# A change to a kernel

A Trainium2 kernel in raw Bass. Each change is traced through the code before it is run; then its result is given, and at the end why.

## The inputs

From the reference program:

~~~python
D_MODEL = 1024
BATCH = 1
SEQ = 512
DEPTH = 1
GRID_W = 64
CTX_LEN = 256
MIX_WIDTH = D_MODEL
HG_WIDTH = MIX_WIDTH // 2
HG_HEADS = 4
HG_KDIM = 128
HG_KEYS = HG_HEADS * HG_KDIM
HG_VDIM = HG_WIDTH // HG_HEADS
SC_WIDTH = MIX_WIDTH - HG_WIDTH
CONV_W = 3
CHUNK = 32
N_EXPERTS = 16
EC_CAPACITY = 2
EXPERT_DFF = 2 * D_MODEL
N_MOD = 6
EPS = 1e-6
IN_COLS = 3 * HG_KEYS + 2 * HG_WIDTH + 3 * SC_WIDTH
PLE_DIM = 256
NSA_HEADS = 8
NSA_GROUPS = 2
NSA_HPG = NSA_HEADS // NSA_GROUPS
HEAD_DIM = 64
CMP_LEN = 32
CMP_STRIDE = 16
CMP_HIDDEN = 256
SEL_LEN = 64
SEL_TOP = 16
WINDOW = 512
Q_BLOCK = 128
FORCE_SCORE = 1e4
CONV_CH = 512
CONV_WIDTH = 31
D_FF = 2816
FFN_CONV_WIDTH = 3
NEG = -1e30
NSA_Q = NSA_HEADS * HEAD_DIM
NSA_KV = 3 * 2 * NSA_GROUPS * HEAD_DIM
NSA_GATE = 3 * NSA_HEADS
CONV_IN = 2 * CONV_CH
MERGE = 2 * D_MODEL
N_IN = NSA_Q + NSA_KV + NSA_GATE + CONV_IN + MERGE
_drawn_inputs = setup_inputs
def setup_inputs(seed=0):
    out = dict(first_inputs(seed))
    for name, value in second_inputs(seed + 1).items():
        if name != "x":
            out[name + "_2"] = value
    return out
def setup_inputs(seed=0):
    import zlib
    import numpy as np
    out = dict(_drawn_inputs(seed))
    spreads = {}
    factors = {'ctx': 7.592,
     'c_ctx': 8.0,
     'norm_mix': 4.583,
     'norm_ffn': 7.118,
     'hg_norm': 8.0,
     'g_mix_2': 2.791,
     'cmp_pos_k_2': 24.063,
     'cmp_pos_v_2': 22.939,
     'conv_b_2': 4.027,
     'conv_ln_g_2': 2.899,
     'conv_ln_b_2': 8.0,
     'b_conv_out_2': 4.956,
     'ffn_conv_b_2': 4.112,
     'g_ple_2': 27.463}
    for name, (base, spread) in spreads.items():
        noise = np.random.default_rng([zlib.crc32(name.encode()), seed]).standard_normal(out[name].shape)
        drawn = base * np.exp(spread * noise) if base else spread * noise
        out[name] = jnp.asarray(drawn.astype(out[name].dtype))
    for name, factor in factors.items():
        out[name] = (out[name] * factor).astype(out[name].dtype)
    return out
~~~

## The kernel

This version passes the check below. Parts that the changes do not touch are left out, as marked.

~~~python
from contextlib import ExitStack
import concourse.bass as bass
from concourse import mybir
F32 = mybir.dt.float32
F32R = mybir.dt.float32r
I32 = mybir.dt.int32
ALU = mybir.AluOpType
ACT = mybir.ActivationFunctionType
AX = mybir.AxisListType
P = 128
T = 512
D = 1024
# ... lines 13 to 19 stand in the diff
    "pe_pre", "pe_ada", "pe_proj", "pe_scores", "pe_scan", "pe_inter", "pe_fill", "pe_mix", "pe_route", "pe_gather",
    "pe_up", "pe_down", "pe_comb", "pe_sq", "pe_z", "pe_cmp", "pe_att", "pe_val", "pe_mrg", "pe_ffn", "pe_ple", "pe_fin",
    "consts", "stage0", "cp0", "acc", "a_pre", "v_pre", "adatmp", "adaT", "uh", "hx", "ul_v",
    "a_proj", "v_proj", "a_gla", "v_gla", "state", "a_fill", "v_fill", "g_y",
    "a_mix", "v_mix", "xt", "sq", "sqs", "wsq", "a_route", "v_route", "v_gather", "a_up", "v_up", "hT", "ys",
# ... lines 25 to 33 left out
def build_program(nc, I, out):
    ctx = ExitStack()
    with ctx:
        s = {n: ctx.enter_context(nc.semaphore("s_" + n)) for n in DMA_SEMS + SEMS}
        at, bank_of, count = {}, {}, {}
        def up(ins, name, *key):
            ins.then_inc(s[name], 1)
            count[name] = at[(name, *key)] = at[name] = count.get(name, 0) + 1
        def so_far(name):
            return count.get(name, 0)
        def val(name, *key):
            return at.get((name, *key) if key else name, 1) if counting else at[(name, *key) if key else name]
        NW = 53200
        M = 24832
# ... lines 48 to 53 left out
        low, high = lay("low", 0, M, F32), lay("high", M, NW - M, F32)
        banks = [ctx.enter_context(nc.psum_tensor(f"bank{i}", [P, 512], F32)) for i in range(8)]
        cursor = [0]
        rounded, full = {}, {}
        def mem(n, at_=None):
            if at_ is None:
                at_ = cursor[0]
                cursor[0] += n
            assert at_ + n <= NW, (at_, n)
            assert at_ + n <= M or at_ >= M
            return low[:, at_:at_ + n] if at_ < M else high[:, at_ - M:at_ - M + n]
# ... lines 65 to 72 left out
        def v3(ap, a):
            return ap.rearrange("p (a b) -> p a b", a=a)
# ... lines 75 to 78 left out
        ident = mem(128)
        onesD = mem(128)
        onesC = mem(128)
        ones256 = mem(256)
        epst = mem(1)
# ... lines 84 to 92 left out
        small = mem(600)
# ... lines 94 to 97 left out
        XT_AT = cursor[0]
        mem(8 * T)
        XT = v3(own(8 * T, XT_AT), 8)
# ... lines 101 to 129 left out
        sq1 = [mem(512, M + 6144), mem(512, M + 6656)]
# ... lines 131 to 149 left out
        sq2 = [mem(512, M + 24704), mem(512, M + 25216)]
        sum2, wsum2 = mem(512, M + 25728), mem(512, M + 26240)
# ... lines 152 to 181 left out
        st = [small[:, 24 * i:24 * i + 24] for i in range(4)]
# ... lines 183 to 190 left out
        V2H, V2L = v3(memR(4096, M + 8192), 8), v3(memR(4096, M + 13440), 8)
        sq3 = [mem(512, M + 26112), mem(512, M + 26624)]
        rstd3 = mem(512, M + 25600)
        scaled_up = {"fg": mem(512, M + 26112), "fv": mem(512, M + 26624)}
        GF = [mem(512, M + a_) for a_ in (*range(0, 8192, 512), 12288, 12800, 17536, 18048, 18560, 19456)]
        fg = [mem(512, M + 19456 + 512 * i) for i in range(2)]
        fv = [mem(512, M + 20480 + 512 * i) for i in range(2)]
# ... lines 198 to 207 stand in the diff
            fill_at[tile] += n
            assert fill_at[tile] <= 128
            (rows1 if tile else rows0).append((stage[r0:r0 + n, tile, :], src))
            col[name] = PT[:, tile, r0:r0 + n]
        R = "(r c) -> r c"
# ... lines 213 to 223 left out
        lrows("conv_b", I["conv_b_2"][0].rearrange(R, c=P), 4, 2)
        lrows("ln_g", I["conv_ln_g_2"][0].rearrange(R, c=P), 4, 2)
        lrows("ln_b", I["conv_ln_b_2"][0].rearrange(R, c=P), 4, 2)
        lrows("b_co", I["b_conv_out_2"][0].rearrange(R, c=P), 8, 2)
        lrows("fcw2", I["ffn_conv_w_2"][0][2:3, :].rearrange("k (r c) -> (k r) c", c=P), 44, 3)
# ... lines 229 to 235 stand in the diff
            def parts(slot):
                dst = slot[:, 0:8 * n].rearrange("p (k n) -> p k n", k=8)
                return [(dst, w[:, c0:c0 + n].rearrange("(k p) n -> p k n", p=P))]
# ... lines 239 to 244 left out
        def rows(w, r0, nk):
# ... lines 246 to 280 left out
        ZF, VI, ZB, QC, GC, GATEC, VC_, GATEB, WO = range(9)
# ... lines 282 to 289 left out
        CG, CV, KV, KVG, Q2, CK1, WO2, GA1, GB1, CO2, WO3 = (N1 + i for i in (0, 1, 2, 3, 4, 5, 7, 8, 10, 12, 13))
# ... lines 291 to 294 left out
        PLE = len(chunks)
        chunks += [(pleparts, 2048, True)]
        PG = len(chunks)
# ... lines 298 to 312 left out
        PH, PL = (v3(memR(1024, slot_at[2 * pair[PLE] + i] + 2048), 2) for i in range(2))
# ... lines 314 to 316 left out
        def a_divide(a, c, pieces=range(4)):
            for i in pieces:
                if c in (ZF, CG):
                    a.wait_ge(s[f"{'zf' if c == ZF else 'cg'}{i}"], 16)
# ... lines 321 to 334 left out
        ada_at = [M + 18432, slot_at[3], M + 14336, slot_at[2]]
        ada_order = (2, 0, 3, 1)
        early = [own(4096, a_) for a_ in ada_at]
# ... lines 338 to 344 stand in the diff
            i = 4 * d + h
            return lb[:, i:i + 1], oml[:, i:i + 1], noml[:, i:i + 1]
        NSQ = [0, 8, 24, 32, 40, 48]
        off = [0, 128, 384, 768]
        offk = [0, 512, 896, 1152]
        def sync(sp):
            def load_chunk(c):
                for i, (dst, src) in enumerate(chunks[c][0](whole(c))):
                    sp.dma_start(dst, src).then_inc(s[{ZF: f"zf{i}", CG: f"cg{i}"}.get(c, f"w{pair[c]}")], 16)
# ... lines 354 to 356 left out
            for dst, src in rows0:
                sp.dma_start(dst, src).then_inc(s["rows0"], 16)
# ... lines 359 to 366 left out
            sp.dma_start(ctok, I["ctx"][0].rearrange("(t p) d -> p t d", p=P)).then_inc(s["ctx"], 16)
            for dst, src in rows1:
                sp.dma_start(dst, src).then_inc(s["rows"], 16)
# ... lines 370 to 374 left out
            ):
                sp.dma_start(dst, src).then_inc(s["small"], 16)
# ... lines 377 to 443 left out
                            sp.dma_start(moe_slot[NTH[n - 1 + e_] % NSLOT][:, c0:c1], src[:, c0:c1]).then_inc(s[f"{name}{e_}"], 16)
            for c in range(N1, NC_):
                if c < N1 + 2:
# ... lines 447 to 462 stand in the diff
            return ("pe_down", p, r - 8) if r >= 8 else ("pe_up", p, r // 4, r % 4)
        def freed(c):
            fixed = {ZF: ("pe_proj", "cgate", 0, 1), VI: ("pe_proj", "vctx", 1), ZB: ("pe_proj", "sigb", 3),
                     QC: ("pe_proj", "q", 3), GC: ("pe_proj", "gtok", 3), GATEC: ("pe_fill", "c", 3),
                     VC_: ("pe_fill", "v", 3), GATEB: ("pe_fill", "b", 3), WO: ("pe_mix", "res", 3),
                     WO + 1: ("pe_mix", "res", 7), CG: ("pe_z", "cg"), CV: ("pe_z", "ci", 3), KV: ("pe_z", "ct", 0),
# ... lines 469 to 476 stand in the diff
                return ("pe_ffn", "fv", 2 * (c - UP) + 1)
            h, i = divmod(c - DN, 3)
            return ("pe_ffn", "dn", h, KD[i][0] + KD[i][1] - 1)
        def tensor(pe):
# ... lines 481 to 485 left out
            def take(key, *reader):
                b = turn["order"][turn["i"] % len(turn["order"])]
                turn["i"] += 1
                after(b)
                free[b], bank_of[key] = reader, b
                return banks[b]
            def claim(b, key, *reader):
                after(b)
                free[b], bank_of[key] = reader, b
                return banks[b]
            def hold(key, *reader):
                o = take(key, *reader)
                i_ = turn["i"] % len(turn["order"])
                turn["order"] = [x_ for x_ in turn["order"][i_:] + turn["order"][:i_] if x_ != bank_of[key]]
                turn["i"] = 0
                return o
            def let_go(key):
                i_ = turn["i"] % len(turn["order"])
                turn["order"] = turn["order"][i_:] + turn["order"][:i_] + [bank_of[key]]
                turn["i"] = 0
            def weights(c, k, nk):
                q = ((k + 1) * 4 - 1) // nk
                for i in (q - 1, q):
                    if i >= 0 and (c, i) not in ready:
                        ready.add((c, i))
                        pe.wait_ge(s["lo_v"], val("lo_v", c, i))
            def three(o, wh, wl, xh, xl, first, last):
                pe.matmul(o, wh, xh, start=first, stop=False)
                pe.matmul(o, wl, xh, start=False, stop=False)
                return pe.matmul(o, wh, xl, start=False, stop=last)
            def tiles(c, nk):
                n = chunks[c][1] // nk
                return (z[:, 0:nk * n].rearrange("p (k n) -> p k n", k=nk) for z in (high_part(c), low_part(c)))
            def turn_blocks(o, blocks):
                for n, b in enumerate(blocks):
                    k, m = b.shape[0], b.shape[1]
                    ins = pe.transpose(o[:, m * n:m * n + m] if k == P else o[:, k * n:k * n + k], b, ident[0:k, 0:k])
                return ins
            def project(o, c, j, xh, xl, nk=8, m=128, ks=None):
                wh, wl = tiles(c, nk)
                z = slice(128 * j, 128 * j + m)
                for k in ks or range(nk):
                    weights(c, k, nk)
                    ins = three(o, wh[:, k, z], wl[:, k, z], xh[:, k, :], xl[:, k, :], k == 0, k == nk - 1)
                return ins
            def project_tokens(o, c, t, xh, xl):
                wh, wl = tiles(c, 8)
                z = slice(128 * t, 128 * t + 128)
                for k in range(8):
                    weights(c, k, 8)
                    ins = three(o[:, 0:512], xh[:, k, z], xl[:, k, z], wh[:, k, :], wl[:, k, :], k == 0, k == 7)
                return ins
            pe.wait_ge(s["rows0"], 16 * len(rows0))
            pe.wait_ge(s["consts"], val("consts", "ident"))
            o = take(("pt",), "v_pre", "pt")
            up(pe.transpose(o[:, 0:128], stage[:, 0, :], ident), "pe_pre", "pt")
            def ada_columns(c, *bs):
                key = ("ada", c)
# ... lines 544 to 573 left out
            def ctx_gate(c, d):
                wh, wl = tiles(c, 8)
# ... lines 576 to 599 left out
            wh, wl = tiles(ZF, 8)
# ... lines 601 to 621 left out
            pe.wait_ge(s["rows"], 16 * len(rows1))
# ... lines 623 to 652 left out
            def conv(which, j):
                c, reader = VC_, ("v_fill", "u", j)
                o = take(("cv", which, j), *reader)
                up(project(o[:, :], c, j, UH, UL), "pe_fill", which, j)
            def conv_half(which, j, half):
                c, reader = (GATEB, ("v_fill", "yb", j)) if which == "b" else (GATEC, ("a_fill", "c", j))
# ... lines 659 to 663 left out
            def gla(d):
                K = gK[d]
                pe.wait_ge(s["v_gla"], val("v_gla", "gates", d))
# ... lines 667 to 676 left out
                for t in range(4):
# ... lines 678 to 683 left out
                    for h in range(4):
                        ins = pe.matmul(banks[t][:, 128 * h:128 * h + 128], scT[t % 2][:, 128 * h:128 * h + 128],
                                        vtok[:, t, 128 * h:128 * h + 128], start=d == 0 and h == 0, stop=False,
                                        skip_group_check=True)
# ... lines 688 to 923 left out
            def u2_ready(gen, k):
                pe.wait_ge(s["u2h"], val("u2h", gen, k))
                pe.wait_ge(s["u2l_v"], val("u2l_v", gen, k))
            def four(c, os_, gen, xh, xl, between=()):
                wh, wl = tiles(c, 8)
                for k in range(8):
                    weights(c, k, 8)
                    if gen:
                        u2_ready(gen, k)
                    else:
                        pe.wait_ge(s["v_mrg"], val("v_mrg", "ml", k))
                    for j in range(4):
                        z = slice(128 * j, 128 * j + 128)
                        ins = three(os_[j][:, :], wh[:, k, z], wl[:, k, z], xh[:, k, :], xl[:, k, :], k == 0, k == 7)
                    if k == 2:
                        for f_, *arg in between:
                            f_(*arg)
                return ins
# ... lines 942 to 961 left out
            for j in range(4):
                if j == 1:
                    for name, row in (("rr", 0), ("r1", 32)):
                        o = take((name,), "a_fin1", name)
                        pe.wait_ge(s["a_fin1"], val("a_fin1", "root"))
# ... lines 967 to 975 left out
            def columns(c, c0, m, i):
                o = take(("ct", i), "a_z", "ct", i)
                wh, wl = tiles(c, 8)
# ... lines 979 to 1023 left out
            def hidden_rows():
                o = claim(0, ("cm",), "a_cmp", "rows")
                pe.wait_ge(s["w1"], landed[CK1 + 1])
# ... lines 1027 to 1032 left out
            def hidden_turned():
                o = claim(1, ("cmT",), "a_cmp", "hid")
                pe.wait_ge(s["a_cmp"], val("a_cmp", "rows"))
# ... lines 1036 to 1062 left out
            def turned(un, g):
                Pb = scored_at(un)
                pe.wait_ge(s["g_att"], val("g_att", un, g, 3))
                for n, kts in enumerate(([0], [1], [2, 3])):
                    reader = "turned_v" if n == 1 else "turned_a"
# ... lines 1068 to 1080 left out
            def values(un):
# ... lines 1082 to 1088 left out
                for kt in range(4):
                    n = min(kt, 2)
                    reader = "turned_v" if n == 1 else "turned_a"
                    for g in range(2):
                        pe.wait_ge(s[reader], val(reader, un, g, n))
# ... lines 1094 to 1122 left out
            for d in range(8):
                wh, wl = tiles(WO2, 4)
# ... lines 1125 to 1149 left out
            for d in range(8):
                wh, wl = tiles(CO2, 4)
# ... lines 1152 to 1162 left out
            os_ = [take(("fg" if j < 2 else "fv", j % 2), "v_ffn", "sfg" if j < 2 else "sfv", j % 2) for j in range(4)]
            up(four(UP, os_, 3, V2H, V2L, ((square_sum, 3, "a_ffn", "ln"),)), "pe_ffn", "fv", 1)
            for c in range(1, 11):
                for j in range(2):
                    t = 2 * c + j
# ... lines 1168 to 1173 stand in the diff
                    c = DN + 3 * h + i
                    wh, wl = tiles(c, nk)
                    for k in range(nk):
                        kk = k0 + k
                        n = 22 * h + kk
                        xh, xl = gh[n % 4]
                        weights(c, k, nk)
                        pe.wait_ge(s["gl_v"], val("gl_v", n))
                        for j in range(4):
# ... lines 1183 to 1231 stand in the diff
            def copy(o, i):
                return a.activation(o, i, ACT.Copy)
            def ada_tmp(c):
                n = ada_order.index(c)
                a.wait_ge(s["pe_ada"], val("pe_ada", c))
                if n > 1:
                    a.wait_ge(s["pe_ada"], val("pe_ada", "T", ada_order[n - 2]))
# ... lines 1239 to 1245 stand in the diff
                    name, key_ = ("sqs", (g, max(1, k - 2))) if g in SUMMED else ("pe_sq", done[g][k - 2])
                    a.wait_ge(s[name], val(name, *key_))
                up(a.activation(bufs[k % 2], XT[:, d, :], ACT.Square, scale=gain), "sq", g, d, which)
                done[g].append((g, d, which))
            def inverse_root(o, g, name):
                a.wait_ge(s["pe_sq"], val("pe_sq", g, 7, 0))
                up(a.activation(o, bank("st", g)[:, :], ACT.Ln, bias=epst), name, "ln")
                a.wait_ge(s[name], val(name, "ln"))
                up(a.activation(o, o, ACT.Exp, scale=-0.5), name, "rstd")
# ... lines 1255 to 1266 left out
            for t in range(4):
# ... lines 1268 to 1271 left out
                a.wait_ge(s["pe_pre"], val("pe_pre", "xt", t, 0))
# ... lines 1273 to 1283 left out
            a.wait_ge(s["ctx"], 16)
            a.wait_ge(s["pe_pre"], val("pe_pre", "xt", 3, 1))
# ... lines 1286 to 1296 left out
            def ctx_gate(d):
# ... lines 1298 to 1304 left out
                a.wait_ge(s["a_proj"], val("a_proj", "cg", d, 1))
# ... lines 1306 to 1312 left out
            def gates(d):
# ... lines 1314 to 1336 left out
            a.wait_ge(s["pe_proj"], val("pe_proj", "zf"))
# ... lines 1338 to 1423 left out
            for t in range(4):
                for half in range(2):
                    a.wait_ge(s["pe_route"], val("pe_route", "h2", t, half))
                    o = H2[:, t, 512 * half:512 * half + 512].rearrange("p (k r c) -> p k r c", k=2, r=2)
                    up(a.activation(o, bank("h2", t, half).rearrange("p (k c r) -> p k r c", k=2, r=2), ACT.Copy,
                                    scale=rtok[:, t:t + 1]), "a_route", "h2", t, half)
# ... lines 1430 to 1450 left out
            for d in range(8):
                a.wait_ge(s["xt"], val("xt", "moe", 7, d))
# ... lines 1453 to 1459 left out
            a.wait_ge(s["pe_sq"], val("pe_sq", 2, 7, 0))
            up(a.activation(roots, bank("st", 2)[0:64, :], ACT.Ln, bias=eps12), "a_fin1", "ln")
            a.wait_ge(s["a_fin1"], val("a_fin1", "ln"))
# ... lines 1463 to 1523 left out
            a.wait_ge(s["pe_cmp"], val("pe_cmp", "rows"))
# ... lines 1525 to 1548 left out
            for d in range(8):
                a.wait_ge(s["pe_mrg"], val("pe_mrg", "ya", d))
# ... lines 1551 to 1553 left out
            for d in range(8):
                a.wait_ge(s["pe_mrg"], val("pe_mrg", "ga", d))
# ... lines 1556 to 1560 left out
            for d in range(8):
                a.wait_ge(s["pe_mrg"], val("pe_mrg", "gb", d))
# ... lines 1563 to 1569 left out
                if d == 4:
                    a.wait_ge(s["pe_mrg"], val("pe_mrg", "var"))
# ... lines 1572 to 1575 left out
                    for j in range(4):
                        a.wait_ge(s["v_mrg"], val("v_mrg", "xn", j))
                        up(a.activation(CO[:, j, :], CO[:, j, :], ACT.Silu, scale=col["ln_g"][:, j:j + 1],
                                        bias=col["ln_b"][:, j:j + 1]), "a_mrg", "co", j)
# ... lines 1580 to 1587 left out
            def gained(gen, d, gain, name):
                a.wait_ge(s["xt"], val("xt", name, d))
                up(a.activation(V2H[:, d, :], XT[:, d, :], ACT.Copy, scale=gain[:, d:d + 1]), "u2h", gen, d)
# ... lines 1591 to 1597 left out
            def centre_tap(part, o, t, n):
                a.wait_ge(s["v_ffn"], val("v_ffn", "s" + part, t))
                if t > 1:
                    a.wait_ge(s["v_ffn"], val("v_ffn", "gf", t - 2))
                up(a.activation(o, scaled_up[part], ACT.Identity, scale=col["fcw2"][:, n:n + 1],
                                bias=col["fcb"][:, n:n + 1]), "a_ffn", part, t)
            def hidden_high(n):
                h, kk = divmod(n, 22)
                a.wait_ge(s["v_ffn"], val("v_ffn", "gf", kk))
                if n > 3:
                    a.wait_ge(s["pe_ffn"], val("pe_ffn", "dn", *divmod(n - 4, 22)))
                up(copy(gh[n % 4][0], GF[kk]), "gh", n)
            for t in range(22):
                centre_tap("fg", fg[t % 2], t, t)
                a.wait_ge(s["v_ffn"], val("v_ffn", "fg", t))
# ... lines 1613 to 1619 left out
            for n in range(44):
                h, kk = divmod(n, 22)
                if n and n + 3 < 44:
                    hidden_high(n + 3)
                if h and kk < 4:
                    gained(4, kk, col["g_ple"], "dn")
                if h and kk in (8, 10, 12, 14):
                    square(4, kk // 2 - 4, ("dn", kk // 2 - 4))
# ... lines 1628 to 1670 stand in the diff
            def own_wait(name):
                v.wait_ge(s[name], max(1, so_far(name)))
            up(v.memset(flat(stage), 0.0), "stage0")
            v.memset(eps12[0:32, :], EPS * EPS)
            v.memset(eps12[32:64, :], EPS)
# ... lines 1676 to 1683 left out
            def add_squares(g, d):
                v.wait_ge(s["sq"], val("sq", g, d, 0))
                sq_ = sq2 if g == 2 else sq4
                if d == 1:
                    ins = v.tensor_tensor(SUMMED[g], sq_[0], sq_[1], ALU.add)
                else:
                    own_wait("sqs")
                    ins = v.tensor_tensor(SUMMED[g], SUMMED[g], sq_[d % 2], ALU.add)
                up(ins, "sqs", g, d)
# ... lines 1693 to 1698 left out
            for t in range(4):
# ... lines 1700 to 1702 left out
                v.wait_ge(s["pe_pre"], val("pe_pre", "xt", t, 1))
                up(v.tensor_copy(XT[:, 4:8, 128 * t:128 * t + 128], v3(bank("xt", t, 1)[:, :], 4)), "v_pre", "xt", t, 1)
# ... lines 1705 to 1719 left out
            v.wait_ge(s["a_pre"], val("a_pre", "xt", 3, 0))
# ... lines 1721 to 1792 left out
            def gates(d):
                K = gK[d]
                v.wait_ge(s["a_gla"], val("a_gla", "ln", d, 3))
# ... lines 1796 to 1834 left out
            v.wait_ge(s["small"], 64)
# ... lines 1836 to 1954 left out
            up(v.tensor_copy(sums, bank("st", 1)[0:64, :]), "v_route", "lg")
# ... lines 1956 to 2049 left out
                    up(v.tensor_tensor(o, bank("up", p, 1, fc).rearrange("a (p k) -> a p k", k=4),
                                       stm[:, fc, :].rearrange("a (p k) -> a p k", k=4), ALU.mult), "v_up", p, fc)
# ... lines 2052 to 2184 left out
            def weights(un, g):
                su, ri = st[un % 4][:, 8:16], st[un % 4][:, 16:24]
                v.wait_ge(s["a_att"], val("a_att", "s", un, g, 3))
                up(v.reciprocal(ri[:, 4 * g:4 * g + 4], su[:, 4 * g:4 * g + 4]), "v_att", "ri", un, g)
# ... lines 2189 to 2293 left out
            v.wait_ge(s["pe_mrg"], val("pe_mrg", "mu"))
# ... lines 2295 to 2314 left out
            for d in range(8):
                v.wait_ge(s["pe_mrg"], val("pe_mrg", "yb", d))
# ... lines 2317 to 2326 left out
            def gained(gen, d, gain):
                v.wait_ge(s["u2h"], val("u2h", gen, d))
                up(v.scalar_tensor_tensor(out=V2L[:, d, :], in0=XT[:, d, :], scalar=gain[:, d:d + 1],
                                          in1=V2H[:, d, :].bitcast(F32), op0=ALU.mult, op1=ALU.subtract), "u2l_v", gen, d)
            for d in range(8):
                v.wait_ge(s["pe_mrg"], val("pe_mrg", "wo", max(3, d)))
                up(v.tensor_tensor(XT[:, d, :], bank("wo", d)[:, :], XT[:, d, :], ALU.add), "xt", "wo", d)
# ... lines 2334 to 2347 left out
            v.wait_ge(s["a_ffn"], val("a_ffn", "rstd"))
# ... lines 2349 to 2353 left out
            def outer_taps(part, o, t, n):
                w0, w1_ = col["fcw01"][:, n:n + 1], col["fcw01"][:, 44 + n:45 + n]
# ... lines 2356 to 2364 left out
                up(v.tensor_tensor(gh[n % 4][1], GF[n % 22], gh[n % 4][0].bitcast(F32), ALU.subtract), "gl_v", n)
# ... lines 2366 to 2374 left out
                outer_taps("fg", fg[t % 2], t, t)
# ... lines 2376 to 2381 left out
            for n in range(44):
                h, kk = divmod(n, 22)
# ... lines 2384 to 2392 left out
                if h and kk == 20:
                    for j in range(2):
                        v.wait_ge(s["a_ple"], val("a_ple", "ph", j))
                        up(v.tensor_tensor(PL[:, j, :], bank("ps", j)[:, :], PH[:, j, :].bitcast(F32), ALU.subtract),
                           "v_ple", "pl", j)
                if kk == 21:
# ... lines 2399 to 2449 stand in the diff
            def select(o, op, fill, base, pattern, mult, *key):
                g.wait_ge(s["consts"], max(1, so_far("consts")))
                fresh(g.affine_select(out=o, in_=o, compare_op=op, fill=fill, base=base, pattern=pattern,
                                      channel_multiplier=mult), *key)
# ... lines 2454 to 2464 left out
            for m in blkmask:
                for c in range(4):
                    if c == 0:
                        g.wait_ge(s["consts"], max(1, so_far("consts")))
# ... lines 2469 to 2472 left out
            g.wait_ge(s["consts"], max(1, so_far("consts")))
# ... lines 2474 to 2479 left out
            g.wait_ge(s["consts"], max(1, so_far("consts")))
            fresh(g.memset(cmask[:, :, 31:32], NEG), "cmask1")
            fresh(g.iota(iota1.bitcast(I32), pattern=[[1, 64]], base=1, channel_multiplier=0), "iota0")
            g.wait_ge(s["consts"], max(1, so_far("consts")))
# ... lines 2484 to 2487 left out
            def weights(un, g_):
                Pb, ri = scored_at(un), st[un % 4][:, 16:24]
                i, br = un // 2, un % 2
                g.wait_ge(s["v_att"], val("v_att", "ri", un, g_))
                if un == 0:
                    g.wait_ge(s["a_z"], val("a_z", "gt"))
                for t in range(4):
                    o = Pb[:, 1280 * g_ + off[t]:1280 * g_ + off[t] + 128 * (t + 1)]
                    j, gi = 4 * g_ + t, 8 * (1 + br) + 4 * g_ + i
                    up(g.tensor_scalar(o, o, ri[:, j:j + 1], GT[:, t, gi:gi + 1], ALU.mult, ALU.mult), "g_att", un, g_, t)
# ... lines 2498 to 2532 left out
~~~

## The check

Each version is built for the chip and then run in the instruction-level simulator with its race detector on. The run must end, and the outputs must be finite and agree with the reference within bounds. A version can fail by a data race, a semaphore race, a deadlock, NaN or inf, wrong values, a read of memory that it has not written, or a refusal by the build. The simulator fills memory that was never written with NaN and refuses most reads of bytes that still belong to an earlier tile.

## Change 1, to the kernel above

~~~diff
--- before.py
+++ after.py
@@ -13,7 +13,7 @@
 SLOT = 4096
 EPS = 1e-6
 NEG = -1e30
-DMA_SEMS = (*(f"g{i}" for i in range(6)), *(f"cg{i}" for i in range(4)), *(f"zf{i}" for i in range(4)), "x0", "x1", "rows0", "rows", "small", "ctx", "ada0", "ada1", "ada2", "ada3", "w0", "w1", "ptok", "out",
+DMA_SEMS = (*(f"g{i}" for i in range(6)), *(f"cg{i}" for i in range(4)), *(f"zf{i}" for i in range(4)), "x0", "x1", "rows0", "rows", "small", "ctx", "ada0", "ada1", "ada2", "ada3", "w0", "w1", "ptok", "gf", "out",
             *(f"m{i}" for i in range(7)), "mx", "my", "mg0", "mg1", "mh0", "mh1", "mq0", "mq1")
 SEMS = (
     "hi", "lo_v", "pe_gla",
@@ -198,10 +198,14 @@
         ptok = v3(mem(4 * 256, M + 27136), 4)
         gh = [(memR(512, M + 21504 + 1024 * i), memR(512, M + 22016 + 1024 * i)) for i in range(4)]
         sq4 = sq3
-        E = v3(mem(4096, M), 8)
-        rstd4 = mem(512, M + 20480)
-        OUTT = v3(mem(4096, M + 4096), 4)
-        rfin = small[:, 96:100]
+        E = v3(mem(4096, M), 4)
+        sum4 = mem(512, M + 20480)
+        Y = v3(mem(4096, M + 4096), 4)
+        gfin = mem(1024, M + 21504)
+        gate = [mem(512, M + 22528 + 512 * i) for i in range(4)]
+        spent = [mem(512, M + 24576 + 512 * i) for i in range(2)]
+        rtok4, rfin, bfin = small[:, 100:104], small[:, 96:100], small[:, 104:108]
+        ssf = small[:, 108:116].rearrange("p (t h) -> p t h", h=2)
         col, fill_at, rows0, rows1 = {}, [0] * 5, [], []
         def lrows(name, src, n, tile):
             r0 = fill_at[tile]
@@ -229,7 +233,6 @@
         lrows("fcb", I["ffn_conv_b_2"][0].rearrange(R, c=P), 44, 3)
         lrows("g_ffn", I["g_ffn_2"][0].rearrange(R, c=P), 8, 3)
         lrows("g_ple", I["g_ple_2"][0].rearrange(R, c=P), 8, 3)
-        lrows("g_final", I["g_final_2"].rearrange(R, c=P), 8, 3)
         lrows("pos_k", I["cmp_pos_k_2"][0].rearrange("(m l) d -> m (l d)", l=2), 16, 3)
         lrows("pos_v", I["cmp_pos_v_2"][0].rearrange("(m l) d -> m (l d)", l=2), 16, 4)
         def cols(w, c0, n):
@@ -338,7 +341,7 @@
         def ada_slot(n):
             i = n % 4
             return (i + 2, (n - 22) // 4) if n > 21 and i > 1 else (i, n // 4)
-        SUMMED = {2: sum2, 3: rstd3, 4: rstd4, 5: rstd3}
+        SUMMED = {2: sum2, 3: rstd3, 4: sum4}
         def scored_at(un):
             return PS_first[un] if un < 2 else PS[un % 4]
         def gate_scalars(d, h):
@@ -447,16 +450,18 @@
                     sp.wait_ge(s["pe_down"], val("pe_down", 7, 1 + c - N1))
                 elif c != CK1 + 1:
                     sp.wait_ge(s[freed(c - 2)[0]], val(*freed(c - 2)))
+                if c == PG + 1:
+                    sp.dma_start(gfin, I["g_final_2"].rearrange("(a d) -> a d", a=1).to_broadcast([P, D])).then_inc(s["gf"], 16)
                 if c == GA1:
                     sp.wait_ge(s["pe_val"], val("pe_val", 6))
                 load_chunk(c)
                 if c == UP:
                     sp.dma_start(ptok, I["p_2"][0, 0].rearrange("(t p) d -> p t d", p=P)).then_inc(s["ptok"], 16)
             o_v = out[0].rearrange("(t p) d -> p t d", p=P)
-            for t in (0, 2, 1, 3):
-                name = "v_fin" if t > 1 else "a_fin"
-                sp.wait_ge(s[name], val(name, "o", t))
-                sp.dma_start(o_v[:, t, :], OUTT[:, t, :]).then_inc(s["out"], 16)
+            for t in range(4):
+                sp.wait_ge(s["a_fin"], val("a_fin", "o", t))
+                sp.wait_ge(s["v_fin"], val("v_fin", "o", t))
+                sp.dma_start(o_v[:, t, :], E[:, t, :]).then_inc(s["out"], 16)
             sp.wait_ge(s["out"], 64)
         def moe_used(n):
             p, r = divmod(n // 2, 12)
@@ -469,8 +474,8 @@
                      KVG: ("pe_z", "ct", 2), Q2: ("pe_z", "q2", 3), CK1: ("pe_cmp", "rows"), CK1 + 1: ("pe_cmp", "rows"),
                      WO2: ("pe_mrg", "ya", 7), GA1: ("pe_mrg", "ga", 3), GA1 + 1: ("pe_mrg", "ga", 7),
                      CO2: ("pe_mrg", "yb", 7), GB1: ("pe_mrg", "gb", 3), GB1 + 1: ("pe_mrg", "gb", 7),
-                     WO3: ("pe_mrg", "wo", 3), WO3 + 1: ("pe_mrg", "wo", 7), PLE: ("pe_ple", "e", 7),
-                     PG: ("pe_ple", "pg", 3), PG + 1: ("pe_ple", "pg", 7)}
+                     WO3: ("pe_mrg", "wo", 3), WO3 + 1: ("pe_mrg", "wo", 7), PLE: ("pe_ple", "e", 3, 1),
+                     PG: ("pe_ple", "pg", 3, 0), PG + 1: ("pe_ple", "pg", 3, 1)}
             if c in fixed:
                 return fixed[c]
             if c < DN:
@@ -1168,6 +1173,10 @@
                     for n, part in enumerate(("fg", "fv")):
                         o = take((part, t), "v_ffn", "s" + part, t)
                         up(project(o[:, :], UP + c, 2 * n + j, V2H, V2L), "pe_ffn", part, t)
+            def residual_turned(t, h):
+                o = take(("ht", t, h), "v_ple" if h else "a_ple", "ht", t, h)
+                pe.wait_ge(s["xt"], val("xt", "dn", 4 * h + 3))
+                up(turn_blocks(o, [XT[:, 4 * h + j, 128 * t:128 * t + 128] for j in range(4)]), "pe_ple", "ht", t, h)
             for h in range(2):
                 os_ = [take(("dn", 4 * h + j), "xt", "dn", 4 * h + j) for j in range(4)]
                 for i, (k0, nk) in enumerate(KD):
@@ -1183,49 +1192,44 @@
                             z = slice(128 * j, 128 * j + 128)
                             ins = three(os_[j][:, :], wh[:, k, z], wl[:, k, z], xh, xl, kk == 0, kk == 21)
                         up(ins, "pe_ffn", "dn", h, kk)
+                        if h and kk in (6, 9, 12, 15):
+                            residual_turned(kk // 3 - 2, 0)
                         if h and kk == 19:
                             for j in range(2):
                                 o = take(("ps", j), "v_ple", "pl", j)
                                 pe.wait_ge(s["ptok"], 16)
                                 up(turn_blocks(o, [ptok[:, t, 128 * j:128 * j + 128] for t in range(4)]), "pe_ple", "ps", j)
-            for d in range(8):
-                o = take(("e", d), "v_ple" if d % 2 else "a_ple", "e", d)
-                pe.wait_ge(s["v_ple"], val("v_ple", "pl", 1))
-                up(project(o[:, :], PLE, d, PH, PL, 2), "pe_ple", "e", d)
-            up(four(PG, [take(("pg", d), "v_ple", "sg", d) for d in range(4)], 4, V2H, V2L, ((square_sum, 4, "a_ple", "ln"),)),
-               "pe_ple", "pg", 3)
-            def token_sums(d):
-                name = "sq" if d == 7 else "sqs"
-                pe.wait_ge(s[name], val(name, 5, d, 0) if d == 7 else val(name, 5, d))
-                sq_ = sq4[1] if d == 7 else SUMMED[5]
+            pe.wait_ge(s["v_ple"], val("v_ple", "pl", 1))
+            wh, wl = tiles(PLE, 2)
+            for t in range(4):
+                z = slice(128 * t, 128 * t + 128)
+                for h in range(2):
+                    o = take(("e", t, h), "v_ple" if h else "a_ple", "e", t, h)
+                    for k in range(2):
+                        weights(PLE, k, 2)
+                        x = slice(512 * h, 512 * h + 512)
+                        ins = three(o[:, :], PH[:, k, z], PL[:, k, z], wh[:, k, x], wl[:, k, x], k == 0, k == 1)
+                    up(ins, "pe_ple", "e", t, h)
+            wh, wl = tiles(PG, 8)
+            gates = [take(("pg", t, 0), "a_ple", "pg", t, 0) for t in range(4)]
+            for k in range(8):
+                weights(PG, k, 8)
+                u2_ready(4, k)
                 for t in range(4):
-                    ins = pe.matmul(st5[:, 2 * t:2 * t + 2], sq_[:, 128 * t:128 * t + 128], onesD[:, 0:2],
-                                    start=d == 6 and t == 0, stop=d == 7 and t == 3, skip_group_check=True)
-                up(ins, "pe_sq", 5, d, 0)
-            def out_rows(half, ds):
-                for d in ds:
-                    name = "v_ple" if d == 7 else "a_ple"
-                    pe.wait_ge(s[name], val(name, "yt", d))
-                for t in range(4):
-                    if ds[0] % 4 == 0:
-                        take(("o", t, half), *(("a_fin" if t < 2 else "v_fin", "o", t) if half else ("v_fin", "half", t)))
-                    o = banks[bank_of["o", t, half]]
-                    for d in ds:
-                        ins = pe.transpose(o[:, 128 * (d % 4):128 * (d % 4) + 128], E[:, d, 128 * t:128 * t + 128], ident)
-                    if ds[-1] % 4 == 3:
-                        up(ins, "pe_fin", t, half)
-            for j in range(4):
-                o = take(("pg", 4 + j), "v_ple", "sg", 4 + j)
-                up(project(o[:, :], PG + 1, j, V2H, V2L), "pe_ple", "pg", 4 + j)
-                if j == 0:
-                    st5 = hold(("st", 5), "a_fin", "root")
-                elif j == 2:
-                    out_rows(0, (0, 1, 2, 3))
-            token_sums(6)
-            out_rows(1, (4, 5, 6))
-            token_sums(7)
-            out_rows(1, (7,))
-            let_go(("st", 5))
+                    z = slice(128 * t, 128 * t + 128)
+                    ins = three(gates[t][:, :], V2H[:, k, z], V2L[:, k, z], wh[:, k, :], wl[:, k, :], k == 0, k == 7)
+                    if k == 7:
+                        up(ins, "pe_ple", "pg", t, 0)
+                if k == 3:
+                    o = take(("st", 4), "a_ple", "ln")
+                    pe.wait_ge(s["sqs"], val("sqs", 4, 7))
+                    for t in range(4):
+                        ins = pe.matmul(o[:, 2 * t:2 * t + 2], sum4[:, 128 * t:128 * t + 128], onesD[:, 0:2], start=True, stop=True)
+                    up(ins, "pe_sq", 4, 7, 0)
+            for t in range(4):
+                residual_turned(t, 1)
+                o = take(("pg", t, 1), "a_ple", "pg", t, 1)
+                up(project_tokens(o, PG + 1, t, V2H, V2L), "pe_ple", "pg", t, 1)
         def scalar(a):
             def bank(*key):
                 return banks[bank_of[key]] if key in bank_of else banks[0]
@@ -1239,7 +1243,7 @@
                 up(copy(adatmp[n % 2], bank("ada", c)[:, :]), "adatmp", c)
             done = {g: [] for g in range(1, 6)}
             def square(g, d, ready_key, which=0, gain=1.0):
-                bufs = (sq1, sq2, sq3, sq4, sq4)[g - 1]
+                bufs = (sq1, sq2, sq3, sq4)[g - 1]
                 k = len(done[g])
                 a.wait_ge(s["xt"], val("xt", *ready_key))
                 if k > 1:
@@ -1628,43 +1632,64 @@
                 for i, (k0, nk) in enumerate(KD):
                     if kk - k0 == nk // 2:
                         a_divide(a, DN + 3 * h + i + 1)
+                if h and kk in (7, 10, 13, 16):
+                    t = kk // 3 - 2
+                    a.wait_ge(s["pe_ple"], val("pe_ple", "ht", t, 0))
+                    up(copy(Y[:, t, 0:512], bank("ht", t, 0)[:, :]), "a_ple", "ht", t, 0)
             for j in range(2):
                 a.wait_ge(s["pe_ple"], val("pe_ple", "ps", j))
                 up(copy(PH[:, j, :], bank("ps", j)[:, :]), "a_ple", "ph", j)
-            def keep_e(d):
-                a.wait_ge(s["pe_ple"], val("pe_ple", "e", d))
-                up(copy(E[:, d, :], bank("e", d)[:, :]), "a_ple", "e", d)
-            for d in range(0, 8, 2):
-                if d == 6:
+            def keep_e(t):
+                a.wait_ge(s["pe_ple"], val("pe_ple", "e", t, 0))
+                up(copy(E[:, t, 0:512], bank("e", t, 0)[:, :]), "a_ple", "e", t, 0)
+            for t in range(4):
+                if t == 3:
                     a_divide(a, PG, [0, 1])
-                keep_e(d)
-                if d < 4:
-                    gained(4, 4 + d, col["g_ple"], "dn")
-                    gained(4, 5 + d, col["g_ple"], "dn")
+                keep_e(t)
+                if t < 2:
+                    gained(4, 4 + 2 * t, col["g_ple"], "dn")
+                    gained(4, 5 + 2 * t, col["g_ple"], "dn")
             a_divide(a, PG, [2, 3])
             for d in range(4, 8):
                 square(4, d, ("dn", d))
-            inverse_root(rstd4, 4, "a_ple")
+            a.wait_ge(s["pe_sq"], val("pe_sq", 4, 7, 0))
+            up(a.activation(rtok4, v3(bank("st", 4)[:, 0:8], 4)[:, :, 0], ACT.Ln, bias=epst), "a_ple", "ln")
+            a.wait_ge(s["a_ple"], val("a_ple", "ln"))
+            up(a.activation(rtok4, rtok4, ACT.Exp, scale=-0.5), "a_ple", "rstd")
             a_divide(a, PG + 1)
-            def squared(d):
-                square(5, d, ("pg", d))
-                up(a.activation(E[:, d, :], XT[:, d, :], ACT.Copy, scale=col["g_final"][:, d:d + 1]), "a_ple", "yt", d)
-            for d in range(8):
-                if d > 4:
-                    squared(d - 1)
-                a.wait_ge(s["v_ple"], val("v_ple", "sg", d))
-                up(a.activation(fg[d % 2], fg[d % 2], ACT.Sigmoid), "a_ple", "pg", d)
-                for q in {3: (0, 1), 4: (2, 3)}.get(d, ()):
-                    squared(q)
-            a.activation(small[:, 592:593], epst, ACT.Sqrt)
-            square(5, 7, ("pg", 7))
-            a.wait_ge(s["pe_sq"], val("pe_sq", 5, 7, 0))
-            up(a.activation(rfin, v3(bank("st", 5)[:, 0:8], 4)[:, :, 0], ACT.Sqrt, bias=epst), "a_fin", "root")
-            a.wait_ge(s["v_fin"], val("v_fin", "r"))
-            for t in range(2):
-                a.wait_ge(s["pe_fin"], val("pe_fin", t, 1))
-                a.activation(OUTT[:, t, 512:1024], bank("o", t, 1)[:, :], ACT.Copy, scale=rfin[:, t:t + 1])
-                up(a.activation(OUTT[:, t, 0:512], OUTT[:, t, 0:512], ACT.Copy, scale=rfin[:, t:t + 1]), "a_fin", "o", t)
+            a.wait_ge(s["a_ple"], val("a_ple", "rstd"))
+            def gate_of(t, h):
+                a.wait_ge(s["pe_ple"], val("pe_ple", "pg", t, h))
+                if h:
+                    a.wait_ge(s["xt"], val("xt", "pg", t, 0))
+                up(a.activation(gate[t], bank("pg", t, h)[:, :], ACT.Sigmoid, scale=rtok4[:, t:t + 1]), "a_ple", "pg", t, h)
+            def squares(t, h):
+                a.wait_ge(s["xt"], val("xt", "pg", t, h))
+                if (t, h) != (0, 0):
+                    a.wait_ge(s["a_fin"], so_far("a_fin"))
+                up(a.activation(spent[t % 2], Y[:, t, 512 * h:512 * h + 512], ACT.Square, accum_out=ssf[:, t, h:h + 1]),
+                   "a_fin", "sq", t, h)
+            def root(t):
+                a.wait_ge(s["v_fin"], val("v_fin", "b", t))
+                a.wait_ge(s["a_fin"], val("a_fin", "sq", t, 1))
+                up(a.activation(rfin[:, t:t + 1], ssf[:, t, 1:2], ACT.Sqrt, scale=1.0 / D, bias=bfin[:, t:t + 1]), "a_fin", "root", t)
+            def first_half(t):
+                a.wait_ge(s["v_fin"], val("v_fin", "r", t))
+                a.wait_ge(s["v_fin"], val("v_fin", "g", t, 0))
+                up(a.activation(E[:, t, 0:512], E[:, t, 0:512], ACT.Copy, scale=rfin[:, t:t + 1]), "a_fin", "o", t)
+            for t in range(4):
+                gate_of(t, 0)
+            for t in range(4):
+                squares(t, 0)
+            for t in range(4):
+                gate_of(t, 1)
+                if t == 3:
+                    a.activation(small[:, 592:593], epst, ACT.Sqrt)
+                squares(t, 1)
+                for t_ in {1: (0, 1), 2: (2,), 3: (3,)}.get(t, ()):
+                    root(t_)
+                for t_ in {1: (0, 1), 2: (2,), 3: (3,)}.get(t, ()):
+                    first_half(t_)
         def vector(v):
             def bank(*key):
                 return banks[bank_of[key]] if key in bank_of else banks[0]
@@ -2399,51 +2424,60 @@
                     v.wait_ge(s["pe_ffn"], val("pe_ffn", "dn", h, 21))
                     for d in range(4 * h, 4 * h + 4):
                         up(v.tensor_tensor(XT[:, d, :], bank("dn", d)[:, :], XT[:, d, :], ALU.add), "xt", "dn", d)
-            def keep_e(d):
-                v.wait_ge(s["pe_ple"], val("pe_ple", "e", d))
-                up(v.tensor_copy(E[:, d, :], bank("e", d)[:, :]), "v_ple", "e", d)
-            for d in range(1, 8, 2):
-                keep_e(d)
-                if d == 5:
+            def keep_e(t):
+                v.wait_ge(s["pe_ple"], val("pe_ple", "e", t, 1))
+                up(v.tensor_copy(E[:, t, 512:1024], bank("e", t, 1)[:, :]), "v_ple", "e", t, 1)
+            for t in range(4):
+                keep_e(t)
+                if t == 2:
                     v_divide(v, PG, [0, 1])
-                gained(4, 4 + d // 2, col["g_ple"])
+                gained(4, 4 + t, col["g_ple"])
             v_divide(v, PG, [2, 3])
             for d in range(4, 8):
                 add_squares(4, d)
             v_divide(v, PG + 1)
-            def token_scale(d):
-                v.wait_ge(s["pe_ple"], val("pe_ple", "pg", max(3, d)))
-                if d > 1:
-                    v.wait_ge(s["xt"], val("xt", "pg", d - 2))
-                up(v.tensor_tensor(fg[d % 2], bank("pg", d)[:, :], rstd4, ALU.mult), "v_ple", "sg", d)
-            v.wait_ge(s["a_ple"], val("a_ple", "rstd"))
-            token_scale(0)
-            for d in range(8):
-                for q in {4: (1,), 5: (2, 3), 6: (4,), 7: (5, 6)}.get(d, ()):
-                    add_squares(5, q)
-                if d < 3:
-                    token_scale(d + 1)
-                elif d > 3:
-                    token_scale(d)
-                v.wait_ge(s["a_ple"], val("a_ple", "pg", d))
-                if d == 0:
-                    v.wait_ge(s["v_ple"], val("v_ple", "e", 7))
-                up(v.tensor_tensor(fg[d % 2], fg[d % 2], E[:, d, :], ALU.mult), "v_ple", "g", d)
+            def added(t, h):
+                z = slice(512 * h, 512 * h + 512)
+                v.wait_ge(s["a_ple"], val("a_ple", "pg", t, h))
+                v.wait_ge(s["v_ple" if h else "a_ple"], val("v_ple" if h else "a_ple", "e", t, h))
+                up(v.tensor_tensor(gate[t], gate[t], E[:, t, z], ALU.mult), "v_ple", "g", t, h)
+                if h:
+                    v.wait_ge(s["v_ple"], val("v_ple", "ht", t, 1))
+                else:
+                    v.wait_ge(s["a_ple"], val("a_ple", "ht", t, 0))
                 own_wait("v_ple")
-                up(v.tensor_tensor(XT[:, d, :], XT[:, d, :], fg[d % 2], ALU.add), "xt", "pg", d)
-                if d == 6:
-                    for t in range(4):
-                        v.wait_ge(s["pe_fin"], val("pe_fin", t, 0))
-                        up(v.tensor_copy(OUTT[:, t, 0:512], bank("o", t, 0)[:, :]), "v_fin", "half", t)
-            v.wait_ge(s["xt"], val("xt", "pg", 7))
-            up(v.tensor_scalar(E[:, 7, :], XT[:, 7, :], col["g_final"][:, 7:8], None, ALU.mult), "v_ple", "yt", 7)
-            v.wait_ge(s["a_fin"], val("a_fin", "root"))
-            up(v.reciprocal(rfin, rfin), "v_fin", "r")
-            own_wait("v_fin")
-            for t in range(2, 4):
-                v.wait_ge(s["pe_fin"], val("pe_fin", t, 1))
-                v.tensor_scalar(OUTT[:, t, 512:1024], bank("o", t, 1)[:, :], rfin[:, t:t + 1], None, ALU.mult)
-                up(v.tensor_scalar(OUTT[:, t, 0:512], OUTT[:, t, 0:512], rfin[:, t:t + 1], None, ALU.mult), "v_fin", "o", t)
+                up(v.tensor_tensor(Y[:, t, z], Y[:, t, z], gate[t], ALU.add), "xt", "pg", t, h)
+            def final_gain(t, h):
+                z = slice(512 * h, 512 * h + 512)
+                v.wait_ge(s["gf"], 16)
+                v.wait_ge(s["xt"], val("xt", "pg", t, h))
+                up(v.tensor_tensor(E[:, t, z], Y[:, t, z], gfin[:, z], ALU.mult), "v_fin", "g", t, h)
+            def first_sum(t):
+                v.wait_ge(s["a_fin"], val("a_fin", "sq", t, 0))
+                up(v.tensor_scalar(bfin[:, t:t + 1], ssf[:, t, 0:1], 1.0 / D, EPS, ALU.mult, ALU.add), "v_fin", "b", t)
+            def second_half(t):
+                v.wait_ge(s["a_fin"], val("a_fin", "root", t))
+                up(v.reciprocal(rfin[:, t:t + 1], rfin[:, t:t + 1]), "v_fin", "r", t)
+                v.wait_ge(s["v_fin"], val("v_fin", "r", t))
+                up(v.tensor_scalar(E[:, t, 512:1024], E[:, t, 512:1024], rfin[:, t:t + 1], None, ALU.mult), "v_fin", "o", t)
+            def residual_kept(t):
+                v.wait_ge(s["pe_ple"], val("pe_ple", "ht", t, 1))
+                up(v.tensor_copy(Y[:, t, 512:1024], bank("ht", t, 1)[:, :]), "v_ple", "ht", t, 1)
+            residual_kept(0)
+            for t in range(4):
+                added(t, 0)
+            residual_kept(1)
+            for t in range(4):
+                final_gain(t, 0)
+            for t in range(4):
+                first_sum(t)
+            for t in range(4):
+                if t > 1:
+                    residual_kept(t)
+                added(t, 1)
+                final_gain(t, 1)
+                for t_ in {1: (0, 1), 2: (2,), 3: (3,)}.get(t, ()):
+                    second_half(t_)
         def gpsimd(g):
             def fresh(ins, *key):
                 up(ins, "consts", *key)
~~~

### Trace

1. The diff, hunk by hunk.
   - DMA_SEMS gains `gf`.
   - E becomes [P,4,1024] at M. Y replaces OUTT at M+4096. sum4 is at M+20480, gfin at M+21504, gate at M+22528 to M+24576, spent at M+24576 to M+25600. rfin, rtok4, bfin and ssf use small[96:116].
   - `g_final` leaves the rows, and SUMMED loses key 5.
   - Sync loads gfin and stores E after a_fin and v_fin. `freed` gets new keys.
   - PE adds `residual_turned` inside the down projection. It computes e and pg in token layout and takes the sums of squares as four matmuls into `st 4`.
   - ACT copies ht into Y at h=1, kk 7, 10, 13, 16. It then runs the sigmoid, square, root and scaling steps.
   - DVE copies the second halves, then does gating, residual, final gain and reciprocal.

2. Tail addresses. gh spans M+21504 to M+25600. gfin, gate and spent lie inside it, ending exactly where rstd3 starts (M+25600). The gfin DMA is issued at c == PG+1 after `sp.wait_ge(s[freed(c - 2)[0]], ...)`, and freed(PLE) is `pe_ple e 3 1`. PE issued that matmul after dn(1,21), which had waited for gl_v 43, and matmuls complete in program order. Every gh access is therefore over. gate and spent are written only after pg matmuls, which come later still.

3. Early writes into Y. GF[0..15] sit at M+512*i. `Y = v3(mem(4096, M + 4096), 4)` has 1024 words per t, so the first halves land as follows:
   - t=0: M+4096, which is GF[8].
   - t=1: M+5120, which is GF[10].
   - t=2: M+6144, which is GF[12].
   - t=3: M+7168, which is GF[14].

   In the second half of the down projection GF[kk] is still live. ACT reads it in `hidden_high(n)`, and DVE reads it in `v.tensor_tensor(gh[n % 4][1], GF[n % 22], gh[n % 4][0]...)`, signalled as gl_v n. For h=1, n is 22+kk, so GF[8] is last read at n=30 and GF[10] at n=32.

4. Is ACT's own read over? At kk=7, n is 29, and `hidden_high(n + 3)` has just issued n=32. The high copies of GF[8] and GF[10] are therefore earlier on the same queue. ACT's read precedes its write in issue order; no printed wait shows that it is over.

5. Is DVE's read over before ACT writes Y[:,0,0:512]? ACT waits for `pe_ple ht 0 0`. PE issues it at `kk in (6, 9, 12, 15)`, that is, after dn(1,6), n=28. Before that matmul PE waited `gl_v` at val(28). The transpose itself waits only for xt dn 3, posted by DVE at h=0, kk=21, and for a bank that the rotation frees. Gl_v 28 says nothing of gl_v 29 or 30, which DVE issues later in order. ACT's other nearby wait is in hidden_high(32): `pe_ffn dn` for n-4 = 28, the same bound. Gl_v 30 needs gh 30, which ACT can have posted once dn 26 was done, but nothing returns from gl_v 30 to ACT before the copy.

6. Trip t=1. PE turns after dn(1,9), n=31, so gl_v 31 is covered. GF[10] is read by gl_v 32. ACT at kk=10 has hidden_high(35), which waited dn 31. One DVE read again remains uncovered. Trip t=2: PE after dn(1,12), n=34, has waited gl_v 34, the read of GF[12]; covered. Trip t=3: after dn(1,15), n=37, against gl_v 36; covered. Only the first two trips lack an edge.

7. Could another printed wait supply it? The squares at kk=8 and 10 wait for xt dn 0 and 1, posted before h=1. The `sqs` wait appears from the third square, kk=12, after both writes. `weights` on PE at kk=6 waits lo_v of chunk DN+3, pieces needed for k up to 6; that chunk's first piece was needed at kk=0, and no printed line places a piece of it after gl_v 30. The rest of a_divide (lines 321 onward) and of the DVE loop (2384 to 2392) are left out. The printed order has no gl_v wait on ACT.

8. E in the same region. E covers GF[0..7]. `keep_e` on both engines follows pe_ple e, and PE issues e after `v_ple pl 1` and after dn(1,21), so gl_v 43 has been passed. The DVE half of Y goes to GF[9], 11, 13 and 15 after ht(t,1), issued later still. Both close.

9. Banks and deadlock in the tail. After e, rotation gives pg(t,0) four banks, st 4 the fifth, ht(0,1) the sixth, pg(0,1) the seventh, ht(1,1) the eighth, and pg(1,1) the bank of pg(0,0). That last one needs ACT gate_of(0,0), which needs only rstd and pg. DVE's residual_kept(1) waits for ht(1,1), whose bank was read long before. root(t) needs `v_fin b`, issued before the second-half loop; first_half needs `v_fin r`, from second_half, which needs root(t), issued before first_half. No cycle appears.

10. Sums. Four matmuls with start=True go to separate column pairs of one bank. The Trainium skill's PSUM page says first_mm clears bits, not data, and each group is one matmul, so earlier results stay. sum4 is waited as sqs 4 7. ssf is a raw sum, scaled by 1/D, with bfin carrying the first half and EPS; this is the mean square plus eps.

11. Output. Each store waits a_fin o t and v_fin o t, one for each half. final_gain writes E after `added` read it, with own_wait between; second_half waits `v_fin r`, which follows g on that semaphore. The tail operands are SBUF or PSUM on ACT and DVE, which is legal.

12. Weighing. The tail looks sound. The unclosed places are ACT's writes over GF[8] and GF[10] while DVE's gl_v 30 and 32 reads have no ordering before them. If the copy ran first the low parts would also be wrong, but a race detector meets the missing order sooner. The forecast is a data race in SBUF on the first early Y copy; the remaining doubt is the unprinted ACT and DVE loop lines.

Verdict before the run: it fails with a data race (chance of passing: 22 in 100).

### Result

The version failed with a data race.

~~~text
RaceCondition: Single-core race (core 0)
WRITE(high) without proper synchronization with prior op READ(high) which is DVE instruction #1387, but this WRITE is only synchronized with DVE instructions through #1380.
Prior Instruction I-4854 : DVE TensorTensor wait:S[s_gh]>=31 out=[dt.float32r@r_48896_512_set:[[512, 128], [1, 512]]] in=[dt.float32@high_set+4096:[[28368, 128], [1, 512]], dt.float32@r_48384_512_set:[[512, 128], [1, 512]]] op=AluOpType.subtract  update:S[s_gl_v]++1
Current Instruction I-2012 : ACT Activation wait:S[s_pe_ple]>=1 out=[dt.float32@high_set+4096:[[28368, 128], [1, 512]]] in=[dt.float32@bank7_set:[[512, 128], [1, 512]], 0, 1, 0] func=ActivationFunctionType.Copy  update:S[s_a_ple]++1
~~~

## Trying a fix

Step 5 found it: I-2012 is the ACT copy `ht` 0 from `bank7` into GF[8] at `high`+4096; I-4854 is the DVE read posting `gl_v` 30 (#1387, covered only through #1380). Later turns supply the order, GF[10] included. Separately, six new takes wrap onto an unfinished `dn` bank.

~~~diff
--- before.py
+++ after.py
@@ -1193,9 +1193,9 @@
                             ins = three(os_[j][:, :], wh[:, k, z], wl[:, k, z], xh, xl, kk == 0, kk == 21)
                         up(ins, "pe_ffn", "dn", h, kk)
-                        if h and kk in (6, 9, 12, 15):
+                        if h and kk in (8, 11, 14, 17):
                             residual_turned(kk // 3 - 2, 0)
                         if h and kk == 19:
                             for j in range(2):
-                                o = take(("ps", j), "v_ple", "pl", j)
+                                o = claim(bank_of["ht", j, 0], ("ps", j), "v_ple", "pl", j)
                                 pe.wait_ge(s["ptok"], 16)
                                 up(turn_blocks(o, [ptok[:, t, 128 * j:128 * j + 128] for t in range(4)]), "pe_ple", "ps", j)
@@ -1633,6 +1633,6 @@
                     if kk - k0 == nk // 2:
                         a_divide(a, DN + 3 * h + i + 1)
-                if h and kk in (7, 10, 13, 16):
-                    t = kk // 3 - 2
+                if h and kk in (9, 12, 15, 18):
+                    t = kk // 3 - 3
                     a.wait_ge(s["pe_ple"], val("pe_ple", "ht", t, 0))
                     up(copy(Y[:, t, 0:512], bank("ht", t, 0)[:, :]), "a_ple", "ht", t, 0)
~~~

The turns now follow `gl_v` 30, 33, 36 and 39, past the needed 30, 32, 34 and 36. With eight rotating banks, `ps` 0 would wait for `xt dn` 4, which needs `dn` 1, 21 from the same PE queue: a deadlock behind the race. Claiming banks of copied `ht` tiles avoids it, and both `pl` reads end before `e` reuses them. The long untested tail remains the main risk. Chance of passing: 79 in 100.

The patched version passed the check.

The run confirms the two shifted `kk` lists and the `claim` together; the patched version was not run on a chip. The patch cures the race and moves each turn and copy two iterations later, also for t=2 and t=3, which were already covered. The first turn meets its bound of `gl_v` 30 exactly; only the other three are past theirs. "six new takes" is wrong: the four `ht` takes are new, the two `ps` takes older. That wrap guesses at the left-out `after` and order, so the `claim` is unproven alone.

## Why change 1 failed

A write over bytes that another engine still reads needs a semaphore path from that read; the message shows this write synchronized with DVE only through #1380. Before the change these words were first overwritten by the tail's `"half"` copies, after `gl_v` 43.

On a chip nothing holds ACT back, and the Trainium skill's overview calls unsynced access a real hazard; a late read would spoil the low part of n=30. How often is not run.

The rule for the likely hang, which no run showed: a bank take waits for the bank's last reader, so that reader must not need matmuls later on the same queue. Before the change the `ps` takes would have met the banks of `dn` 0 and 1, already read at h=0.

The trace in hindsight. The real cause was reached. Steps 3, 5 and 6 decided it, and they hold. The result settles step 7's doubt for GF[8]: no left-out line supplied the order. The missing edge for GF[10] was not shown by a run of its own, since the patch moved all four turns at once. The gap is in coverage: step 9 starts its bank count after e, and step 5 passes over "a bank that the rotation frees", so the likely cycle at `ps` 0, kk=19, was missed. That cycle rests on left-out lines, and no run showed it. The trace named no second kind of fault; the patched version has neither unordered write.

To carry over. When a tail buffer is laid over tiles still in use and its writes move earlier, find each tile's last reader on every engine and the wait that carries it. When bank takes are added inside an open accumulation, count the rotation up to the next take.
